# Moving part of the second-half layer-norm scaling from the vector engine to GpSimd, with the semaphores that hand the rows over

A Trainium2 kernel in raw Bass, reviewed for correctness before it was run.

## The reference

~~~python
import jax, jax.numpy as jnp
from jax import lax
import numpy as np
D_MODEL = 1024
BATCH = 1
SEQ = 512
DEPTH = 2
DEC_BATCH = 8
DEC_SEQ = 8
PAST_LEN = 4096
PAGE_SIZE = 128
POOL_WINDOWS = (2, 4, 8, 16)
POOL_GROUPS = 4
POOL_GW = D_MODEL // 16
POOL_W = POOL_GROUPS * POOL_GW
POOL_KEEP = max(POOL_WINDOWS) - 1
MLA_HEADS = 8
QK_NOPE = D_MODEL // 16
QK_ROPE = D_MODEL // 32
V_HEAD = D_MODEL // 16
Q_LORA = 3 * D_MODEL // 8
KV_LORA = D_MODEL // 4
ROPE_THETA = 10000.0
MLA_SCALE = (QK_NOPE + QK_ROPE) ** -0.5
Q_BLOCK = 128
GM_CHUNK = 128
GM_GROUPS = 4
GM_GC = D_MODEL // 16
GM_W = GM_GROUPS * GM_GC
D_FF = ((8 * D_MODEL // 3 + 255) // 256) * 256
CONV_W = 3
N_GATES = 3
IN_SIZES = (POOL_W, Q_LORA, KV_LORA, QK_ROPE, GM_W, GM_W, N_GATES * D_MODEL)
IN_COLS = sum(IN_SIZES)
IN_SPLITS = tuple(int(v) for v in np.cumsum(IN_SIZES)[:-1])
ALPHA = (2.0 * DEPTH) ** 0.25
BETA = (8.0 * DEPTH) ** -0.25
RMS_EPS = 1e-6
LN_EPS = 1e-5
kernel_name = "hybrid_pool_mla_gmlp_deepnorm_step"
def rmsnorm(x, g):
    xf = x.astype(jnp.float32)
    y = xf * lax.rsqrt(jnp.mean(xf * xf, axis=-1, keepdims=True) + RMS_EPS)
    return (y * g).astype(x.dtype)
def layernorm(x, g, b):
    xf = x.astype(jnp.float32)
    mu = jnp.mean(xf, axis=-1, keepdims=True)
    xc = xf - mu
    var = jnp.mean(xc * xc, axis=-1, keepdims=True)
    return (xc * lax.rsqrt(var + LN_EPS) * g + b).astype(x.dtype)
def rope(x, pos):
    half = x.shape[-1] // 2
    inv = ROPE_THETA ** (-jnp.arange(half, dtype=jnp.float32) / half)
    ang = pos.astype(jnp.float32)[:, None] * inv[None, :]
    cos = jnp.cos(ang)[:, None, :]
    sin = jnp.sin(ang)[:, None, :]
    x1 = x[..., :half].astype(jnp.float32)
    x2 = x[..., half:].astype(jnp.float32)
    return jnp.concatenate([x1 * cos - x2 * sin, x1 * sin + x2 * cos], axis=-1).astype(x.dtype)
def pool_mix(z_pre, z, pos, pool_w, pool_scale):
    B, T, _ = z.shape
    P = z_pre.shape[1]
    ext = jnp.concatenate([z_pre.astype(z.dtype), z], axis=1)
    ef = ext.astype(jnp.float32)
    c = jnp.pad(jnp.cumsum(ef, axis=1), ((0, 0), (1, 0), (0, 0)))
    means = []
    for gi, w in enumerate(POOL_WINDOWS):
        sl = slice(gi * POOL_GW, (gi + 1) * POOL_GW)
        s = c[:, P + 1:P + 1 + T, sl] - c[:, P + 1 - w:P + 1 - w + T, sl]
        cnt = jnp.minimum(pos + 1, w).astype(jnp.float32)[None, :, None]
        means.append(s / cnt)
    d = (jnp.concatenate(means, axis=-1) - ef[:, P:]).astype(z.dtype)
    d = d.reshape(B, T, POOL_GROUPS, POOL_GW)
    y = jnp.einsum("btgc,gcd->btgd", d, pool_w).reshape(B, T, POOL_W) * pool_scale
    return y, ext[:, -POOL_KEEP:]
def mla_attend(q_lat, q_pe, q_pos, ckv, kpe, k_pos):
    s = (jnp.einsum("bqhc,bkc->bhqk", q_lat, ckv, preferred_element_type=jnp.float32)
         + jnp.einsum("bqhr,bkr->bhqk", q_pe, kpe, preferred_element_type=jnp.float32)) * MLA_SCALE
    s = jnp.where(k_pos[None, None, None, :] <= q_pos[None, None, :, None], s, -jnp.inf)
    p = jax.nn.softmax(s, axis=-1).astype(ckv.dtype)
    return jnp.einsum("bhqk,bkc->bqhc", p, ckv)
def prompt_attend(q_lat, q_pe, ckv, kpe, pos):
    B, S = q_lat.shape[0], q_lat.shape[1]
    nb = S // Q_BLOCK
    qlb = q_lat.reshape(B, nb, Q_BLOCK, MLA_HEADS, KV_LORA).swapaxes(0, 1)
    qpb = q_pe.reshape(B, nb, Q_BLOCK, MLA_HEADS, QK_ROPE).swapaxes(0, 1)
    posb = pos.reshape(nb, Q_BLOCK)
    def blk(args):
        ql, qp, qpos = args
        return mla_attend(ql, qp, qpos, ckv, kpe, pos)
    o = lax.map(blk, (qlb, qpb, posb))
    return o.swapaxes(0, 1).reshape(B, S, MLA_HEADS, KV_LORA)
def sample_attend(q_lat, q_pe, ckv, kpe, q_pos, ckv_past, kpe_past):
    keys_c = jnp.concatenate([ckv_past.astype(ckv.dtype), ckv], axis=1)
    keys_r = jnp.concatenate([kpe_past.astype(kpe.dtype), kpe], axis=1)
    k_pos = jnp.arange(keys_c.shape[1], dtype=jnp.int32)
    return mla_attend(q_lat, q_pe, q_pos, keys_c, keys_r, k_pos)
def gmlp_mix(u, v, v_g, v_b, w_s, b_s):
    B, T, _ = u.shape
    vn = layernorm(v, v_g, v_b)
    L = min(T, GM_CHUNK)
    nc = T // L
    ws = jnp.tril(w_s[:, :L, :L])
    vc = vn.reshape(B, nc, L, GM_GROUPS, GM_GC)
    s = jnp.einsum("gts,bnsgc->bntgc", ws, vc) + b_s[:, :L].T[None, None, :, :, None]
    return u * s.reshape(B, T, GM_W), vn
def token_mixer(h, pos, pool_pre, attend, lw):
    B, T, _ = h.shape
    z = h @ lw["w_in"]
    a_in, cq, ckv, kr, u, v, g = jnp.split(z, IN_SPLITS, axis=-1)
    ya, pool_tail = pool_mix(pool_pre, a_in, pos, lw["pool_w"], lw["pool_scale"])
    ya = ya @ lw["w_pool_out"]
    cq = rmsnorm(cq, lw["q_norm_g"])
    q = (cq @ lw["w_uq"]).reshape(B, T, MLA_HEADS, QK_NOPE + QK_ROPE)
    q_pe = rope(q[..., QK_NOPE:], pos)
    q_lat = jnp.einsum("bthn,chn->bthc", q[..., :QK_NOPE], lw["w_uk"])
    ckv = rmsnorm(ckv, lw["kv_norm_g"])
    kpe = rope(kr[:, :, None, :], pos)[:, :, 0, :]
    o_lat = attend(q_lat, q_pe, ckv, kpe)
    yb = jnp.einsum("bthc,chv->bthv", o_lat, lw["w_uv"]).reshape(B, T, MLA_HEADS * V_HEAD)
    yb = yb @ lw["w_mla_out"]
    yc, v_rows = gmlp_mix(u, v, lw["v_norm_g"], lw["v_norm_b"], lw["w_spatial"], lw["b_spatial"])
    yc = yc @ lw["w_gmlp_out"]
    gates = jax.nn.sigmoid(g.reshape(B, T, N_GATES, D_MODEL).astype(jnp.float32)).astype(h.dtype)
    m = gates[:, :, 0] * ya + gates[:, :, 1] * yb + gates[:, :, 2] * yc
    return m @ lw["w_out"], (ckv, kpe, pool_tail, v_rows)
def conv_ffn(h, prefix, w_up, conv_w, conv_b, w_down):
    a = h @ w_up
    T = a.shape[1]
    ext = jnp.concatenate([prefix.astype(a.dtype), a], axis=1)
    c = conv_b + conv_w[0] * ext[:, 0:T]
    for k in range(1, CONV_W):
        c = c + conv_w[k] * ext[:, k:k + T]
    gate, up = jnp.split(c, 2, axis=-1)
    y = (jax.nn.silu(gate) * up) @ w_down
    return y, ext[:, -(CONV_W - 1):]
def setup_inputs(seed: int = 0) -> dict:
    key = jax.random.key(seed)
    ks = iter(jax.random.split(key, 40))
    f32 = jnp.float32
    n_pages = PAST_LEN // PAGE_SIZE
    n_used = DEC_BATCH * n_pages
    n_pool = n_used + n_used // 4
    def nrm(shape, scale):
        return jax.random.normal(next(ks), shape, f32) * scale
    def gain(shape):
        return 1.0 + 0.1 * jax.random.normal(next(ks), shape, f32)
    x_prompt = nrm((BATCH, SEQ, D_MODEL), 1.0)
    x_sample = nrm((DEC_BATCH, DEC_SEQ, D_MODEL), 1.0)
    cache_ckv = nrm((DEPTH, n_pool, PAGE_SIZE, KV_LORA), 1.0)
    cache_kpe = nrm((DEPTH, n_pool, PAGE_SIZE, QK_ROPE), 1.0)
    state_pool = nrm((DEPTH, DEC_BATCH, POOL_KEEP, POOL_W), 1.0)
    state_ffn = nrm((DEPTH, DEC_BATCH, CONV_W - 1, 2 * D_FF), 1.0)
    perm = jax.random.permutation(next(ks), n_pool)
    page_table = perm[:n_used].reshape(DEC_BATCH, n_pages).astype(jnp.int32)
    return {
        "x_prompt": x_prompt,
        "x_sample": x_sample,
        "cache_ckv": cache_ckv,
        "cache_kpe": cache_kpe,
        "state_pool": state_pool,
        "state_ffn": state_ffn,
        "page_table": page_table,
        "w_in": nrm((DEPTH, D_MODEL, IN_COLS), D_MODEL ** -0.5),
        "pool_w": nrm((DEPTH, POOL_GROUPS, POOL_GW, POOL_GW), POOL_GW ** -0.5),
        "pool_scale": gain((DEPTH, POOL_W)),
        "w_pool_out": nrm((DEPTH, POOL_W, D_MODEL), POOL_W ** -0.5),
        "q_norm_g": gain((DEPTH, Q_LORA)),
        "w_uq": nrm((DEPTH, Q_LORA, MLA_HEADS * (QK_NOPE + QK_ROPE)), Q_LORA ** -0.5),
        "kv_norm_g": gain((DEPTH, KV_LORA)),
        "w_uk": nrm((DEPTH, KV_LORA, MLA_HEADS, QK_NOPE), KV_LORA ** -0.5),
        "w_uv": nrm((DEPTH, KV_LORA, MLA_HEADS, V_HEAD), KV_LORA ** -0.5),
        "w_mla_out": nrm((DEPTH, MLA_HEADS * V_HEAD, D_MODEL), (MLA_HEADS * V_HEAD) ** -0.5),
        "v_norm_g": gain((DEPTH, GM_W)),
        "v_norm_b": nrm((DEPTH, GM_W), 0.02),
        "w_spatial": nrm((DEPTH, GM_GROUPS, GM_CHUNK, GM_CHUNK), GM_CHUNK ** -0.5),
        "b_spatial": gain((DEPTH, GM_GROUPS, GM_CHUNK)),
        "w_gmlp_out": nrm((DEPTH, GM_W, D_MODEL), GM_W ** -0.5),
        "w_out": nrm((DEPTH, D_MODEL, D_MODEL), BETA * D_MODEL ** -0.5),
        "ln1_g": gain((DEPTH, D_MODEL)),
        "ln1_b": nrm((DEPTH, D_MODEL), 0.02),
        "w_up": nrm((DEPTH, D_MODEL, 2 * D_FF), D_MODEL ** -0.5),
        "conv_w": nrm((DEPTH, CONV_W, 2 * D_FF), CONV_W ** -0.5),
        "conv_b": nrm((DEPTH, 2 * D_FF), 0.02),
        "w_down": nrm((DEPTH, D_FF, D_MODEL), BETA * D_FF ** -0.5),
        "ln2_g": gain((DEPTH, D_MODEL)),
        "ln2_b": nrm((DEPTH, D_MODEL), 0.02),
    }
def reference(x_prompt, x_sample, cache_ckv, cache_kpe, state_pool, state_ffn, page_table,
              w_in, pool_w, pool_scale, w_pool_out, q_norm_g, w_uq, kv_norm_g, w_uk, w_uv,
              w_mla_out, v_norm_g, v_norm_b, w_spatial, b_spatial, w_gmlp_out, w_out,
              ln1_g, ln1_b, w_up, conv_w, conv_b, w_down, ln2_g, ln2_b):
    B, S, _ = x_prompt.shape
    DB, T, _ = x_sample.shape
    ps = cache_ckv.shape[2]
    n_pages = page_table.shape[1]
    past = n_pages * ps
    pos_p = jnp.arange(S, dtype=jnp.int32)
    pos_s = past + jnp.arange(T, dtype=jnp.int32)
    xp, xs = x_prompt, x_sample
    ckv_p_l, kpe_p_l, ckv_s_l, kpe_s_l = [], [], [], []
    pool_p_l, pool_s_l, ffn_p_l, ffn_s_l, gv_s_l = [], [], [], [], []
    for l in range(DEPTH):
        lw = {"w_in": w_in[l], "pool_w": pool_w[l], "pool_scale": pool_scale[l],
              "w_pool_out": w_pool_out[l], "q_norm_g": q_norm_g[l], "w_uq": w_uq[l],
              "kv_norm_g": kv_norm_g[l], "w_uk": w_uk[l], "w_uv": w_uv[l],
              "w_mla_out": w_mla_out[l], "v_norm_g": v_norm_g[l], "v_norm_b": v_norm_b[l],
              "w_spatial": w_spatial[l], "b_spatial": b_spatial[l],
              "w_gmlp_out": w_gmlp_out[l], "w_out": w_out[l]}
        mix_p, (ckv_p, kpe_p, tail_p, _) = token_mixer(
            xp, pos_p, jnp.zeros((B, POOL_KEEP, POOL_W), xp.dtype),
            lambda ql, qp, c, k: prompt_attend(ql, qp, c, k, pos_p), lw)
        xp = layernorm(ALPHA * xp + mix_p, ln1_g[l], ln1_b[l])
        ffn_p, conv_tail_p = conv_ffn(xp, jnp.zeros((B, CONV_W - 1, 2 * D_FF), xp.dtype),
                                      w_up[l], conv_w[l], conv_b[l], w_down[l])
        xp = layernorm(ALPHA * xp + ffn_p, ln2_g[l], ln2_b[l])
        ckv_past = cache_ckv[l, page_table].reshape(DB, past, KV_LORA)
        kpe_past = cache_kpe[l, page_table].reshape(DB, past, QK_ROPE)
        mix_s, (ckv_s, kpe_s, tail_s, v_s) = token_mixer(
            xs, pos_s, state_pool[l],
            lambda ql, qp, c, k: sample_attend(ql, qp, c, k, pos_s, ckv_past, kpe_past), lw)
        xs = layernorm(ALPHA * xs + mix_s, ln1_g[l], ln1_b[l])
        ffn_s, conv_tail_s = conv_ffn(xs, state_ffn[l], w_up[l], conv_w[l], conv_b[l], w_down[l])
        xs = layernorm(ALPHA * xs + ffn_s, ln2_g[l], ln2_b[l])
        ckv_p_l.append(ckv_p)
        kpe_p_l.append(kpe_p)
        ckv_s_l.append(ckv_s)
        kpe_s_l.append(kpe_s)
        pool_p_l.append(tail_p)
        pool_s_l.append(tail_s)
        ffn_p_l.append(conv_tail_p)
        ffn_s_l.append(conv_tail_s)
        gv_s_l.append(v_s)
    n_new_pages = (B * S) // ps
    new_ckv_prompt = jnp.stack(ckv_p_l).reshape(DEPTH, n_new_pages, ps, KV_LORA)
    new_kpe_prompt = jnp.stack(kpe_p_l).reshape(DEPTH, n_new_pages, ps, QK_ROPE)
    new_ckv_sample = jnp.stack(ckv_s_l)
    new_kpe_sample = jnp.stack(kpe_s_l)
    new_pool_prompt = jnp.stack(pool_p_l)
    new_pool_sample = jnp.stack(pool_s_l)
    new_ffn_prompt = jnp.stack(ffn_p_l)
    new_ffn_sample = jnp.stack(ffn_s_l)
    new_gmlp_v_sample = jnp.stack(gv_s_l)
    return (xp, xs, new_ckv_prompt, new_kpe_prompt, new_ckv_sample, new_kpe_sample,
            new_pool_prompt, new_pool_sample, new_ffn_prompt, new_ffn_sample, new_gmlp_v_sample)
_drawn_inputs = setup_inputs
def setup_inputs(seed=0):
    import zlib
    import numpy as np
    out = dict(_drawn_inputs(seed))
    spreads = {}
    factors = {'cache_ckv': 8.0, 'cache_kpe': 8.0, 'q_norm_g': 8.0, 'v_norm_b': 3.007, 'conv_b': 6.681}
    for name, (base, spread) in spreads.items():
        noise = np.random.default_rng([zlib.crc32(name.encode()), seed]).standard_normal(out[name].shape)
        drawn = base * np.exp(spread * noise) if base else spread * noise
        out[name] = __import__('jax').numpy.asarray(drawn.astype(out[name].dtype))
    for name, factor in factors.items():
        out[name] = (out[name] * factor).astype(out[name].dtype)
    return out
~~~

## The kernel before

This version passed the check below.

Parts that the change does not touch are left out, as marked.

~~~python
from contextlib import ExitStack
import concourse.bass as bass
from concourse import mybir
F32 = mybir.dt.float32
F32R = mybir.dt.float32r
I32 = mybir.dt.int32
ALU = mybir.AluOpType
ACT = mybir.ActivationFunctionType
AX = mybir.AxisListType
P = 128
D = 1024
DT = D // P
SEQ = 512
DB, DS = 8, 8
NS = DB * DS
T = SEQ + NS
HT = T // 2
DEPTH = 2
PAGES = 32
WINDOWS = (2, 4, 8, 16)
KEEP = max(WINDOWS) - 1
HEADS, NOPE, ROPE, VH = 8, 64, 32, 64
QL, KL = 384, 256
QT, KT = QL // P, KL // P
FF = 2816
FT = FF // P
FH = FT // 2
SCALE = float((NOPE + ROPE) ** -0.5)
ALPHA = float((2.0 * DEPTH) ** 0.25)
RMS_EPS, LN_EPS = 1e-6, 1e-5
NEG = -1.0e30
KR0 = 256 + QL + KL
UV0 = KR0 + ROPE
GATE0 = UV0 + 512
EXTP = KEEP + SEQ
EXTS = KEEP + DS
EXT = EXTP + DB * EXTS
CVP, CVS = 2 + SEQ, 2 + DS
CV = CVP + DB * CVS
GP = 2
NG = PAGES // GP
NQ = 4
NU2 = DB * NG // NQ
HP = P // 2
ROPE_AT = (0, 2, 1, 3)
ROW = 2 * KL + HP
KEYS_AT = ROW
FROW = ROW + 4 * P
W_IN, W_UQ, W_MIX, W_OUT, W_FFN = 0, 12, 14, 46, 54
W_HALF = 2 * FH + DT
NW = W_FFN + 2 * W_HALF
UW = FH * P
WSTEP = 128
IN_FIRST = (0, 1, 2, 3, 4, 10)
UP_FIRST = (0, 2, 4)
U_INA, U_IN, U_UQ, U_MIX, U_OUT, U_UPA = 0, 6, 18, 20, 52, 68
U_FFN, U_DOWN = (74, 104), (96, 126)
NU = 142
M_INA, M_IN, M_UQ, M_MIX, M_OUT, M_UPA = 0, 3, 9, 12, 36, 44
M_FFN, M_DOWN = (47, 62), (58, 73)
NM = 81
def _slots(u):
    if u < U_IN:
        return ((0, 0), (1, 1), (4, 2), (0, 3), (1, 0), (4, 1))[u]
    if U_IN <= u < U_IN + 2:
        return (u % 2, 2 + u % 2)
    if U_FFN[0] <= u < U_FFN[0] + 2:
        return (2 + u % 2, 2 + u % 2)
    if U_OUT <= u < U_UPA:
        return (u % 4, u % 4)
    if U_UPA <= u < U_FFN[0]:
        return ((0, 0), (1, 1), (2, 2), (3, 3), (0, 0), (1, 1))[u - U_UPA]
    if u >= U_DOWN[1]:
        n = u - U_DOWN[1]
        return ((0, 0), (1, 1), (5, 6 if n == 2 else 4), (6, 7 if n == 3 else 5))[n % 4]
    return (u % 2, u % 2)
RAW_OF = [_slots(u)[0] for u in range(NU)] * DEPTH
SPLIT_OF = [_slots(u)[1] for u in range(NU)] * DEPTH
LANDING = [RAW_OF[:u + 1].count(RAW_OF[u]) for u in range(DEPTH * NU)]
RAW_BEFORE = [max([v for v in range(u) if RAW_OF[v] == RAW_OF[u]], default=None) for u in range(DEPTH * NU)]
C_PS, C_QG, C_KG, C_VG, C_VB, C_1G, C_1B, C_2G, C_2B = 0, 2, 5, 7, 9, 11, 19, 27, 35
C_CW, C_CB = 43, 43 + 3 * 2 * FT
NPAR = C_CB + 2 * FT
N_STORES = 7
B_SP, B_WS, B_PW, B_BS, B_BD = 0, 2 * DB * KEEP, 2 * DB * KEEP + 512, 2 * DB * KEEP + 768, 2 * DB * KEEP + 1024
BRANCH_W = B_BD + 4 * NS
N_MEET = 1
CONST_COLS = [("ident", 128), ("rot", 128), ("cos", T), ("sin", T), ("triu", 128), ("cmask", 128),
              ("two_i", 64), ("bmask", 64), ("ones", 128), ("sel", 512), ("swap", 128),
              ("ramp", 32), ("invw", 2), ("maskn", 256), ("pmod", 1), ("rmask", 3)]
CONST_W = sum(n for _, n in CONST_COLS)
def build(nc, x_t, x_save, cache_wide, page_table, branch_in, w_uk, w_ukt, w_uv, state_ffn_t, params,
# ... lines 93 to 95 left out
    with ctx:
        TB = T * 4
# ... lines 98 to 116 left out
        X = at("X", [P, DT, T], F32, r_x)
        XS2 = at("XS2", [P, DT, 2, T], F32R, r_xs)
        XH, XL = XS2[:, :, 0, :], XS2[:, :, 1, :]
        LSQ = at("LS2", [P, DT, 2, T], F32, r_xs)[:, :, 1, :]
        Z = at("Z", [P, 10, T], F32, r_z)
        CQH = at("CQH", [P, QT, T], F32R, r_xs)
        CQL = at("CQL", [P, QT, T], F32R, r_xs + 3 * TB)
        QR = at("QR", [P, 2, T], F32, r_xs + 6 * TB)
        ROT = at("ROT", [P, 3, T], F32, r_xs + 8 * TB)
        QNH = at("QNH", [P, 4, T], F32R, r_m)
        QNL = at("QNL", [P, 4, T], F32R, r_m + 4 * TB)
        QPE = at("QPE", [P, 2, T], F32, r_m + 8 * TB)
        KPF = at("KPF", [P, T], F32, r_m + 10 * TB)
        o = r_m + 11 * TB
        QS = at("QS", [P, 4, NS], F32, o); o += 4 * NS * 4
        CKS = at("CKS", [P, KT, NS], F32, o); o += KT * NS * 4
        VN = at("VN", [NS, KL], F32, o); o += KL * 4
        CKH = at("CKH", [P, KT, T], F32R, o); o += KT * TB
        CKL = at("CKL", [P, KT, T], F32R, o); o += KT * TB
        QSPZ1 = at("QSPZ1", [P, 512], F32, o); o += 2048
        assert o <= r_m + 17 * TB
        OAC = at("OAC", [P, DB, KL], F32, r_m + 17 * TB)
        o = r_m
        SQ = at("SQ", [P, 3, T], F32, o); o += 3 * TB
        T2 = at("T2", [P, 2, EXT], F32, o); o += 2 * EXT * 4
        RS = at("RS", [P, 3, T], F32, o); o += 3 * TB
        VT = at("VT", [P, 5, 256], F32, o); o += 5120
        WST = at("WST", [P, 4, P], F32, o); o += 2048
        BDW = at("BDW", [NS, 4, NS], F32, o); o += 1024
        T1 = at("T1", [P, 2, EXT], F32, o); o += 2 * EXT * 4
        EX = at("EX", [P, 2, EXT], F32, o); o += 2 * EXT * 4
        o = max(o, r_m + 17 * TB)
        BRI = at("BRI", [P, BRANCH_W], F32, o); o += BRANCH_W * 4
        assert o <= r_m + 2 * FH * TB
        SQV = at("SQV", [P, 2, T], F32, o); o += 2 * TB
        assert o <= r_m + 2 * FH * TB
        DD = at("DD", [P, 2, T], F32, r_t)
        YA = at("YA", [P, 2, T], F32, r_y)
        YC = at("YC", [P, 2, T], F32, r_y + 2 * TB)
        YL = at("YL", [P, 4, T], F32R, r_y)
        OLS = at("OLS", [P, KT, 512], F32, r_m)
        WUK2 = at("WUK2", [P, KT, 512], F32, r_q)
        WUKT = at("WUKT", [P, 4, KL], F32, r_q + 4096)
        KNH = at("KNH", [P, 4, SEQ], F32R, r_q)
        QSF = at("QSF", [P, KT, 512], F32, r_q + 8192)
        QSPZ0 = at("QSPZ0", [P, 512], F32, r_q + 12288)
        WUV = at("WUV", [P, KT, 512], F32, r_q + 14336)
        QSP = (QSPZ0, QSPZ1)
        RAW = [at(f"RAW{n}", [P, NQ, FROW], F32, o) for n, o in
               enumerate((r_x, r_w, r_xs, r_xs + NQ * FROW * 4))]
        assert NQ * FROW * 4 <= DT * TB and 2 * NQ * FROW * 4 <= 2 * DT * TB
        o = r_w + NQ * FROW * 4
        KNL = at("KNL", [P, 4, SEQ], F32R, o); o += 8192
        PP = at("PP", [P, 2, SEQ], F32, o); o += 4096
        QSR = at("QSR", [P, KT, 512], F32, o); o += 4096
# ... lines 172 to 174 left out
        PT = at("PT", [P, 4, P], F32, o); o += 2048
        assert o <= r_z + 11 * TB
        DG = at("DG", [P, DB, NS], F32, r_t)
        PRB = at("PRB", [P, 512], F32, r_t)
        o = r_t + 2048
        NMX = at("NMX", [P, DB, 5], F32, o); o += DB * 5 * 4
        SU = at("SU", [P, DB, 4], F32, o); o += DB * 16
        AL = at("AL", [P, DB, 4], F32, o); o += DB * 16
        LR = at("LR", [P, DB], F32, o); o += DB * 4
        MXI = at("MXI", [P, 4], F32, o); o += 16
        SUI = at("SUI", [P, 4], F32, o); o += 16
        CMB = at("CMB", [P, 2, DB], F32, o); o += 2 * DB * 4
        CDF = at("CDF", [P, 2, DB], F32, o); o += 2 * DB * 4
        CEX = at("CEX", [P, 2, DB], F32, o); o += 2 * DB * 4
        CWT = at("CWT", [P, 2, DB], F32, o); o += 2 * DB * 4
        VT8 = at("VT8", [P, 4, 512], F32, r_m + 11 * TB + (4 + KT) * NS * 4 + KL * 4)
        WUKH = at("WUKH", [P, KT, 512], F32R, r_z)
        WUKL = at("WUKL", [P, KT, 512], F32R, r_z + 6 * TB)
        WUVL = at("WUVL", [P, KT, 512], F32R, r_z + 4096)
        WUVH = at("WUVH", [P, KT, 512], F32R, r_z + 8 * TB)
        MAX = at("MAX", [P, 2, 16, 2], F32, r_t + 4096)
        SUM = at("SUM", [P, 2, 16, 2], F32, r_t + 4096 + 256)
        YBH = at("YBH", [P, 4, T], F32R, r_z)
        YBL = at("YBL", [P, 4, T], F32R, r_z + 4 * TB)
        SIG = at("SIG", [P, 3, T], F32, r_z + 8 * TB)
        YH = at("YH", [P, 4, T], F32R, r_q)
        MX = at("MX", [P, T], F32, r_q + 4 * TB)
        MT = at("MT", [P, T], F32, r_q + 5 * TB)
        MH = at("MH", [P, DT, T], F32R, r_m)
        ML = at("ML", [P, DT, T], F32R, r_m + DT * TB)
        XS = at("XS", [P, T], F32, r_q)
        RN = at("RN", [P, T], F32, r_q + TB)
        SS = at("SS", [P, T], F32, r_q + 2 * TB)
        SFT = at("SFT", [P, 2 * FT, 16], F32, r_z + 22528)
        o = r_z
        EB = at("EB", [P, 2, CV], F32, o); o += 2 * CV * 4
        CC = at("CC", [P, 2, CV], F32, o); o += 2 * CV * 4
        SL = at("SL", [P, CV], F32, o); o += CV * 4
        HX = at("HX", [P, T], F32, o); o += TB
        STASH = at("STASH", [P, 6, HT], F32, o); o += 6 * HT * 4
        assert o <= r_z + 22528
        TAIL = at("TAIL", [P, 2 * FH, 18], F32, r_t)
        HH = at("HH", [P, FH, T], F32R, r_m)
        HL = at("HL", [P, FH, T], F32R, r_m + FH * TB)
        WS = [at(f"WS{n}", [P, UW if n in (0, 1, 5, 6) else D], F32, o) for n, o in
              enumerate((r_w, r_w + 3 * UW * 4, r_m + 16 * TB, r_m + 16 * TB + D * 4, r_t, r_q + 3 * TB, r_q + 3 * TB + UW * 4))]
        WH = [at(f"WH{n}", [P, D if n in (2, 3) else UW], F32R, o) for n, o in
              enumerate((r_w + UW * 4, r_w + 4 * UW * 4, r_y, r_q + 8192, r_z, r_z + 2 * UW * 4,
                         r_xs, r_xs + 2 * UW * 4))]
        WL = [at(f"WL{n}", [P, D if n in (2, 3) else UW], F32R, o) for n, o in
              enumerate((r_w + 2 * UW * 4, r_w + 5 * UW * 4, r_y + D * 4, r_q + 8192 + D * 4,
                         r_z + UW * 4, r_z + 3 * UW * 4, r_xs + UW * 4, r_xs + 3 * UW * 4))]
        CST = at("CST", [P, CONST_W], F32, r_c)
        PARS = at("PARS", [P, DEPTH * NPAR], F32, r_p)
        IDXS = at("IDXS", [P, 2, DB * NG], I32, r_i)
        PTB = at("PTB", [P, DB * PAGES], I32, r_z + 3 * TB)
        PTF = at("PTF", [P, 2, DB * NG], F32, r_z + 3 * TB + 1024)
        SPL = BRI[:, B_SP:B_WS].rearrange("p (i n) -> p i n", i=2)
        WSN = BRI[:, B_WS:B_PW].rearrange("p (g t) -> p g t", g=4)
        PWB = BRI[:, B_PW:B_BS].rearrange("p (i d) -> p i d", i=2)
        BDI = BRI[0:NS, B_BD:BRANCH_W].rearrange("p (g t) -> p g t", g=4)
        BSP = BRI[:, B_BS:B_BD].rearrange("p (i t) -> p i t", i=2)
        col, C = 0, {}
        for name, n in CONST_COLS:
            C[name] = CST[:, col:col + n]
            col += n
        KPZ1 = at("KPZ1", [P, SEQ], F32, r_m + 17 * TB + DB * KL * 4)
        assert DB * KL * 4 + SEQ * 4 <= 5 * TB
        KPZ = (KPF, KPZ1)
        PS = ctx.enter_context(nc.psum_tensor("PS", [P, 8, 512], F32))
        CREDIT = {
            "mm_done0": 1, "mm_done1": 1, "mm_free0": 1, "mm_free1": 1,
            "pv_mm": 3, "o_acc": 1,
            "e_free0": 1, "e_free1": 1,
        }
        S = {}
        for names in (
                "w_landed0 w_landed1 w_landed2 w_landed3 w_landed4 w_landed5 w_landed6 w_hi w_lo",
                "mm_done0 mm_done1 mm_free0 mm_free1",
                "met_pe met_act met_dve past",
                "consts params table x_in0 x_in1 x_in2 x_in3 x_in_b x_hi x_saved y_stored "
                "stored",
                "n_xs n_sum n_xc n_sq n_sqs n_ss n_var n_std n_xn n_x n_hi n_lo",
                "br_in z_ev v_sum v_centred v_sq v_ss v_var v_std v_scaled v_norm v_turned vt",
                "q_sq q_ss q_var q_std kv_sq kv_ss kv_var kv_std q_lat kv_lat",
                "mask dd ya_mm ya tl sp_mm yc_bias yc",
                "wuk_in wuv_in cq_hi cq_lo ck_hi ck_lo kr_rot rot_read kpe qn_hi qr rq_mm rq_ev qpe vn_mm "
                "qs_mm qs_even qs_odd qsp_mm",
                "g_landed0 g_landed1 g_landed2 g_landed3 qs_turned",
                "in_mm in_max in_exp in_turned in_pt in_pv in_set in_set_odd s_mm s_max s_exp p_turned "
                "pt_ev pv_mm o_acc cmb sw_mm cdf cex dg ol_mm ols",
                "wuk2_in pre_hi pre_lo kn_mm kn_hi kn_lo v_mm v_even v_odd",
                "a_s_mm a_max a_exp a_scaled a_turned a_pt0 a_pt1 a_pv yb_hi yb_lo",
                "xr_hi xr_lo y_hi y_lo m_sum m_hi m_lo",
                "sf_in e_prefix0 e_prefix1 e_free0 e_free1 c_ready silu h_ready h_hi h_lo",
        ):
            for name in names.split():
                S[name] = ctx.enter_context(nc.semaphore("s_" + name))
        def past(e):
            e.sem_inc(S["past"], 1)
        def raw_of(u):
            return RAW[u % 4]
        def score_bank(u):
            return 2 * (u % 2)
        def score_banks(u):
            return PS[:, score_bank(u):score_bank(u) + 2, 0:256]
# ... lines 281 to 285 left out
        def meet(e, mine, l, k):
# ... lines 287 to 289 left out
            past(e)
        def half_of(half):
            return slice(half * HT, (half + 1) * HT)
        def param(l, c):
            return PARS[:, l * NPAR + c:l * NPAR + c + 1]
        def ln(n, half, k=DT):
# ... lines 296 to 310 left out
        def _(sp):
# ... lines 312 to 330 left out
            for l in range(DEPTH):
                for a in range(1 if l == 0 else 0, 6):
                    if a == 2 and l > 0:
                        sp.wait_ge(S["stored"], l * N_STORES * 16)
                        past(sp)
                    fetch(l, U_INA + a, W_IN + IN_FIRST[a], D)
                    if l == 0 and a in (3, 4):
                        k = slice(4 * (a - 3), 4 * (a - 2))
                        sp.dma_start(X[:, k, HT:T], x_t[:, k, HT:T]).then_inc(S["x_in_b"], 16)
# ... lines 340 to 371 left out
            for half in range(2):
                for c in range(4):
                    k = slice(2 * c, 2 * c + 2)
                    sp.wait_ge(S["n_x"], ln(2 * DEPTH - 1, half, 2 * c + 2))
                    sp.dma_start(o_y[:, k, half_of(half)], X[:, k, half_of(half)]).then_inc(S["y_stored"], 16)
            sp.wait_ge(S["y_stored"], 128)
        @block.gpsimd
        def _(pool):
            for name, n in CREDIT.items():
                pool.sem_inc(S[name], n)
            def norm(l, n, m0):
                def sum_up(half, k):
                    u = 8 * half + k
                    pool.wait_ge(S[f"mm_free{u % 2}"], CREDIT[f"mm_free{u % 2}"] + l * NM + m0 + u // 2 + 1)
                    if k == 0:
                        return
                    h = half_of(half)
                    pool.tensor_tensor(XS[:, h], X[:, 0, h] if k == 1 else XS[:, h], X[:, k, h], ALU.add)
                    ins = pool.drain()
                    if k == (DT - 1, DT - 2)[half]:
                        ins.then_inc(S["n_xs"], 1)
                def sum_squares(half, k):
                    pool.wait_ge(S["n_sq"], ln(n, half, k + 1))
                    h = half_of(half)
                    pool.tensor_tensor(SS[:, h], LSQ[:, 0, h] if k == 1 else SS[:, h], LSQ[:, k, h], ALU.add)
                    ins = pool.drain()
                    if k == (DT - 1, DT - 3)[half]:
                        ins.then_inc(S["n_sqs"], 1)
                def add_bias(half, k):
                    pool.wait_ge(S["n_lo"], ln(n + 1, half, k + 1))
                    h = half_of(half)
                    pool.tensor_scalar(X[:, k, h], X[:, k, h], param(l, (C_1B, C_2B)[n % 2] + k), None, ALU.add)\
                        .then_inc(S["n_x"], 1)
                last = n == 2 * DEPTH - 1
                for k in range(DT):
                    sum_up(0, k)
                for k in range(1, DT):
                    sum_squares(0, k)
                for k in range(DT - 1):
                    sum_up(1, k)
                if not last:
                    for k in range(1, DT - 2):
                        sum_squares(1, k)
                    for half in range(2):
                        for k in range(DT):
                            add_bias(half, k)
                            if n % 2 == 1 and k % 4 == 3:
                                pool.wait_ge(S["n_x"], ln(n, half, k + 1))
                                ks = slice(k - 3, k + 1)
                                pool.dma_start(x_save[:, ks, half_of(half)], X[:, ks, half_of(half)])\
                                    .then_inc(S["x_saved"], 16)
            for l in range(DEPTH):
                for u in range(NU2):
                    b, j = u // 4, u % 4
                    if u == 0 and l == 0:
                        pool.wait_ge(S["mask"], 1)
                        pool.wait_ge(S["n_lo"], ln(0, 1))
                    if u == 0 and l > 0:
                        pool.wait_ge(S["x_saved"], 64 * l)
                    if u == 1:
                        pool.wait_ge(S["mm_done0"], CREDIT["mm_done0"] + l * NM + M_UQ + 2)
                        pool.wait_ge(S["w_lo"], l * NU + U_UQ + 2)
                    if u == 2:
                        for other in ("met_pe", "met_act", "met_dve"):
                            pool.wait_ge(S[other], l * N_MEET + 1)
                    if u >= 4:
                        pool.wait_ge(S["pv_mm"], CREDIT["pv_mm"] + l * NU2 + u - 3)
                    past(pool)
                    for q in range(NQ):
                        g = b * NG + NQ * j + q
                        pool.indirect_dma_start(
                            raw_of(u)[:, q, :], None, cache_wide.rearrange("l n c -> (l n) c"),
                            bass.IndirectOffsetOnAxis(ap=IDXS[:, l, g:g + 1], axis=0))\
                            .then_inc(S[f"g_landed{u % 4}"], 16)
                for n in range(4):
                    pool.wait_ge(S[f"g_landed{n}"], 16 * NQ * landings(l, NU2 - 4 + n))
                past(pool)
                norm(l, 2 * l, M_OUT)
                norm(l, 2 * l + 1, M_DOWN[1])
        @block.scalar
        def _(act):
# ... lines 453 to 469 left out
            def squares(n, half, ks):
                h = half_of(half)
                for k in ks:
                    act.wait_ge(S["n_xc"], ln(n, half, k + 1))
                    nc.scalar.activation(LSQ[:, k, h], X[:, k, h], ACT.Square).then_inc(S["n_sq"], 1)
            def deviation_root(n, half):
                h = half_of(half)
                act.wait_ge(S["n_var"], 2 * n + half + 1)
                nc.scalar.activation(RN[:, h], RN[:, h], ACT.Sqrt).then_inc(S["n_std"], 1)
            def normal_hi(n, half, ks):
                h, b0 = half_of(half), (C_1B, C_2B)[n % 2]
                for k in ks:
                    if n < 0:
                        act.wait_ge(S["x_in_b"], 32)
                        copy(XH[:, k, h], X[:, k, h]).then_inc(S["x_hi"], 1)
                        continue
                    act.wait_ge(S["n_xn"], ln(n, half, k + 1))
                    if n == 2 * DEPTH - 1:
                        nc.scalar.activation(X[:, k, h], X[:, k, h], ACT.Identity,
                                             bias=param(n // 2, b0 + k)).then_inc(S["n_x"], 1)
                    else:
                        nc.scalar.activation(XH[:, k, h], X[:, k, h], ACT.Identity,
                                             bias=param(n // 2, b0 + k)).then_inc(S["n_hi"], 1)
            def half_passes(l, n, u0, m0, width):
                for u in range(16):
                    act.wait_ge(S[f"mm_done{u % 2}"], CREDIT[f"mm_done{u % 2}"] + l * NM + m0 + u // 2 + 1)
                    nxt = l * NU + u0 + u + 4
                    if nxt < DEPTH * NU:
                        if u == 15:
                            act.wait_ge(S["w_lo"], l * NU + u0 + 16)
                        if n % 2 == 1 and u == 2:
                            act.wait_ge(S["h_lo"], (l + 1) * 2 * FH)
                        weight_hi(nxt, width if u < 12 else D)
# ... lines 503 to 542 left out
            for l in range(DEPTH):
# ... lines 544 to 562 left out
                for m in range(12):
# ... lines 564 to 578 left out
                    if m == 4:
                        nc.scalar.activation(SQ[:, :, :], Z[:, 0:3, :], ACT.Square).then_inc(S["q_sq"], 1)
                    if m == 5:
                        act.wait_ge(S["v_var"], l + 1)
                        nc.scalar.activation(RS[:, 2, :], RS[:, 2, :], ACT.Sqrt).then_inc(S["v_std"], 1)
                        act.wait_ge(S["q_var"], l + 1)
                        nc.scalar.activation(RS[:, 0, :], RS[:, 0, :], ACT.Sqrt).then_inc(S["q_std"], 1)
                    if m == 6:
                        act.wait_ge(S["v_scaled"], l + 1)
                        for i in range(2):
                            ins = nc.scalar.activation(Z[:, 8 + i, :], Z[:, 8 + i, :], ACT.Identity,
                                                       bias=param(l, C_VB + i),
                                                       scale=param(l, C_VG + i))
                        ins.then_inc(S["v_norm"], 1)
                    if m == 7:
                        act.wait_ge(S["v_turned"], l + 1)
# ... lines 595 to 600 left out
                    if m == 8:
                        nc.scalar.activation(SQV[:, :, :], Z[:, 3:5, :], ACT.Square).then_inc(S["kv_sq"], 1)
                    if m == 9:
                        act.wait_ge(S["kv_var"], l + 1)
                        nc.scalar.activation(RS[:, 1, :], RS[:, 1, :], ACT.Sqrt).then_inc(S["kv_std"], 1)
                    if m == 10:
                        act.wait_ge(S["tl"], l + 1)
# ... lines 608 to 612 left out
                        nc.scalar.activation(h2(YA[:, 0, :]), pair(3), ACT.Copy, scale=param(l, C_PS))\
                            .then_inc(S["ya"], 1)
                act.wait_ge(S["q_lat"], l * 3 + 3)
                for k in range(QT):
                    copy(CQH[:, k, :], Z[:, k, :]).then_inc(S["cq_hi"], 1)
# ... lines 618 to 630 left out
                def prompt_keys(i):
                    act.wait_ge(S["kn_mm"], l * 4 + i + 1)
                    copy(KNH[:, i, :], PS[:, (0, 1, 4, 5)[i], :]).then_inc(S["kn_hi"], 1)
                act.wait_ge(S["kv_lat"], l + 1)
                act.dma_start(o_ckv[bass.ds(l, 1)].rearrange("o p c t -> p (o c) t"), Z[:, 3:5, :])\
                    .then_inc(S["stored"], 16)
# ... lines 637 to 665 left out
                for ct in range(KT):
                    dst = QSF[:, ct, :].rearrange("p (b i e t) -> p i e b t", b=DB, i=4, e=2)[:, :, 0, :, :]
                    ins = copy(dst, PS[:, 4, ct * 256:(ct + 1) * 256].rearrange("p (i b t) -> p i b t", i=4, b=DB))
                ins.then_inc(S["qs_even"], 1)
                act.wait_ge(S["wuv_in"], (l + 1) * 16)
                copy(WUVH[:, :, :], WUV[:, :, :]).then_inc(S["pre_hi"], 1)
# ... lines 672 to 685 left out
                for e in range(2):
                    half = slice(64 * e, 64 * e + 64)
                    ins = copy(OAC[half, 4 + e:7 + e:2, :], PS[half, 6, :].rearrange("p (t c) -> p t c", t=2))
                ins.then_inc(S["in_set_odd"], 1)
                act.wait_ge(S["v_mm"], l * 5 + 4)
                copy(VT8[:, 0, :], PS[:, 2, :]).then_inc(S["v_even"], 1)
# ... lines 692 to 850 left out
        def _(pe):
# ... lines 852 to 929 left out
            for l in range(DEPTH):
                first_halves(l, 2 * l - 1, U_INA, M_INA, (l - 1, M_DOWN[1]))
                for m in range(12):
# ... lines 933 to 942 left out
                    if m == 5:
                        pe.wait_ge(S["q_sq"], l + 1)
                        sum_over_features(4, [SQ[:, k, :] for k in range(3)]).then_inc(S["q_ss"], 1)
                    if m == 7:
                        pe.wait_ge(S["v_norm"], l + 1)
                        pe.wait_ge(S["q_var"], l + 1)
                        for tt in range(4):
                            for i in range(2):
# ... lines 951 to 970 left out
                    if m == 9:
                        pe.wait_ge(S["kv_sq"], l + 1)
                        pe.wait_ge(S["yc_bias"], l + 1)
                        sum_over_features(6, [SQV[:, k, :] for k in range(2)]).then_inc(S["kv_ss"], 1)
                    if m == 10:
                        pe.wait_ge(S["z_ev"], l * 16 + 14)
# ... lines 977 to 980 left out
                        pe.wait_ge(S["dd"], l * 2 + 2)
                        pe.wait_ge(S["kv_var"], l + 1)
                        for h in range(2):
                            mm = pe.matmul(PS[:, 6 + h, 0:HT], PWB[:, 0, :], DD[:, 0, h * HT:(h + 1) * HT],
# ... lines 985 to 1149 left out
                for u in range(NU2):
                    v = u // 2
                    if u % 2 == 0 and u >= 1:
                        prompt_scores(v)
                        turn_probs(u - 1)
# ... lines 1155 to 1192 left out
                def mix_tile(i, first=False):
                    u, m = U_MIX + 4 * i, M_MIX + 3 * i
                    for g in range(3):
                        tile_of(l, u + g, g % 2, m + g // 2, g % 2, DT, of(XH), of(XL),
                                parts="xr_lo", before=l * DT, among=(0, swap_sums) if first and g == 1 else None)
                        if first and g == 1:
                            sample_outputs()
                        if first and g == 2:
                            sample_values()
                    pe.wait_ge(S["y_lo"], l + 1)
                    for m1, par, k0, kts, yh, yl in ((1, 1, 0, 2, of(YH), of(YL)), (2, 0, 2, 4, of(YBH), of(YBL)),
                                                     (2, 1, 6, 2, of(YH, 2), of(YL, 2))):
                        if first and k0 == 2:
                            pe.wait_ge(S["yb_lo"], (l + 1) * 17)
                        tile_of(l, u + 3, 1, m + m1, par, kts, yh, yl,
# ... lines 1208 to 1214 left out
                for hf in range(2):
                    first = 2 * len(UP_FIRST) if hf == 0 else 0
                    for j in range(first):
                        for par in range(2):
# ... lines 1219 to 1234 left out
        def _(dve):
            def lo(out, x, hi):
                return dve.tensor_tensor(out, x, hi.bitcast(F32), ALU.subtract)
            def weight_lo(u, width=D):
                dve.wait_ge(S["w_hi"], u + 1)
                lo(WL[SPLIT_OF[u]][:, 0:width], WS[RAW_OF[u]][:, 0:width], WH[SPLIT_OF[u]][:, 0:width])\
                    .then_inc(S["w_lo"], 1)
            def weight_lo_in_loop(u, par, width=D):
                dve.wait_ge(S["w_hi"], u + 1)
                lo(WL[par][:, 0:width], WS[par][:, 0:width], WH[par][:, 0:width]).then_inc(S["w_lo"], 1)
            def centre(n, half, ks):
                h = half_of(half)
                for k in ks:
                    dve.wait_ge(S["n_sum"], 2 * n + half + 1)
                    dve.scalar_tensor_tensor(out=X[:, k, h], in0=PS[:, 4 + half, 0:HT], scalar=-1.0 / D,
                                             in1=X[:, k, h], op0=ALU.mult, op1=ALU.add).then_inc(S["n_xc"], 1)
            def variance(n, half):
                dve.wait_ge(S["n_ss"], 2 * n + half + 1)
                dve.tensor_scalar(RN[:, half_of(half)], PS[:, 6 + half, 0:HT], 1.0 / D, LN_EPS, ALU.mult, ALU.add)\
                    .then_inc(S["n_var"], 1)
            def inverse_root(n, half):
                dve.wait_ge(S["n_std"], 2 * n + half + 1)
                dve.reciprocal(RN[:, half_of(half)], RN[:, half_of(half)])
                dve.drain()
            def scaled(n, half, k):
                if n < 0:
                    return
                h = half_of(half)
                dve.scalar_tensor_tensor(out=X[:, k, h], in0=X[:, k, h], scalar=param(n // 2, (C_1G, C_2G)[n % 2] + k),
                                         in1=RN[:, h], op0=ALU.mult, op1=ALU.mult).then_inc(S["n_xn"], 1)
            def normal_lo(n, half, k):
                if n == 2 * DEPTH - 1:
                    return
                if n < 0:
                    split_in(half, k)
                    return
                h = half_of(half)
                dve.wait_ge(S["n_hi"], ln(n, half, k + 1))
                dve.scalar_tensor_tensor(out=XL[:, k, h], in0=X[:, k, h], scalar=param(n // 2, (C_1B, C_2B)[n % 2] + k),
                                         in1=XH[:, k, h].bitcast(F32), op0=ALU.add, op1=ALU.subtract).then_inc(S["n_lo"], 1)
            def half_passes(l, n, u0, m0, width, residual):
                for u in range(16):
                    par, half, k = u % 2, u // 8, u % 8
                    dve.wait_ge(S[f"mm_done{par}"], CREDIT[f"mm_done{par}"] + l * NM + m0 + u // 2 + 1)
                    x = X[:, k, half_of(half)]
                    dve.scalar_tensor_tensor(out=x, in0=x, scalar=residual, in1=PS[:, 2 * par + half, 0:HT],
                                             op0=ALU.mult, op1=ALU.add).then_inc(S[f"mm_free{par}"], 1)
                    if u == 11:
# ... lines 1283 to 1330 left out
            def split_in(half, k):
                h = half_of(half)
                dve.wait_ge(S["x_hi"], 8 * half + k + 1)
                lo(XL[:, k, h], X[:, k, h], XH[:, k, h]).then_inc(S["n_lo"], 1)
# ... lines 1335 to 1353 left out
            for l in range(DEPTH):
# ... lines 1355 to 1378 left out
                def deviation(i):
                    for e, src in ((0, T1), (1, T2)):
# ... lines 1381 to 1384 left out
                        ins = dve.scalar_tensor_tensor(
# ... lines 1386 to 1388 left out
                            op0=ALU.mult, op1=ALU.subtract)
                    ins.then_inc(S["dd"], 1)
                for m in range(11):
                    par = m % 2
# ... lines 1393 to 1395 left out
                    if m == 2:
                        dve.wait_ge(S["v_sum"], l + 1)
                        for i in range(2):
                            ins = dve.scalar_tensor_tensor(out=h2(Z[:, 8 + i, :]), in0=pair(2), scalar=-1.0 / 256,
                                                           in1=h2(Z[:, 8 + i, :]), op0=ALU.mult, op1=ALU.add)
                        ins.then_inc(S["v_centred"], 1)
                    if m == 4:
                        dve.wait_ge(S["v_ss"], l + 1)
                        mean_square(2, 3, 256, LN_EPS, "v_var")
                    if m == 5:
                        dve.wait_ge(S["mm_done1"], CREDIT["mm_done1"] + l * NM + M_IN + 3)
                        pool_tile(0, 1)
                        dve.wait_ge(S["q_ss"], l + 1)
                        mean_square(0, 2, QL, RMS_EPS, "q_var")
                        dve.wait_ge(S["v_std"], l + 1)
                        inverse(2)
                        for i in range(2):
                            ins = dve.tensor_tensor(Z[:, 8 + i, :], Z[:, 8 + i, :], RS[:, 2, :], ALU.mult)
                        ins.then_inc(S["v_scaled"], 1)
                    if m == 6:
                        dve.wait_ge(S["mm_done0"], CREDIT["mm_done0"] + l * NM + M_IN + 4)
                        pool_tile(1, 0)
                        dve.wait_ge(S["q_std"], l + 1)
                        inverse(0)
                    if m == 7:
                        for k in range(QT):
                            dve.scalar_tensor_tensor(out=Z[:, k, :], in0=Z[:, k, :], scalar=param(l, C_QG + k),
                                                     in1=RS[:, 0, :], op0=ALU.mult, op1=ALU.mult).then_inc(S["q_lat"], 1)
                        dve.tensor_tensor(T1[:, :, 1:EXT], EX[:, :, 1:EXT], EX[:, :, 0:EXT - 1], ALU.add)
                        dve.drain()
                        dve.tensor_tensor(T2[:, :, 3:EXT], T1[:, :, 3:EXT], T1[:, :, 1:EXT - 2], ALU.add)
                        dve.drain()
                    if m == 8:
# ... lines 1429 to 1441 left out
                        for i in range(2):
# ... lines 1443 to 1446 left out
                            ins = dve.tensor_tensor(YC[:, i, SEQ:T].rearrange("p (b t) -> p b t", t=DS),
                                                    PS[:, 6, i * NS:(i + 1) * NS].rearrange("p (b t) -> p b t", t=DS),
                                                    bias[:, :, 0:DS].to_broadcast([P, DB, DS]), ALU.add)
                        ins.then_inc(S["yc_bias"], 1)
                    if m == 9:
                        dve.drain()
                        for i in range(2):
                            ins = dve.tensor_copy(T1[:, i, 0:DB * KEEP].rearrange("p (b k) -> p b k", b=DB),
                                                  seqs(EX[:, i, EXTP:EXT], EXTS)[:, :, DS:EXTS])
                        ins.then_inc(S["tl"], 1)
                        dve.wait_ge(S["kv_ss"], l + 1)
                        mean_square(1, 3, KL, RMS_EPS, "kv_var")
                        dve.wait_ge(S["kv_std"], l + 1)
                        inverse(1)
                        for k in range(KT):
                            ins = dve.scalar_tensor_tensor(out=Z[:, 3 + k, :], in0=Z[:, 3 + k, :],
                                                           scalar=param(l, C_KG + k),
                                                           in1=RS[:, 1, :], op0=ALU.mult, op1=ALU.mult)
                        ins.then_inc(S["kv_lat"], 1)
                for k in range(QT):
                    dve.wait_ge(S["cq_hi"], l * QT + k + 1)
# ... lines 1468 to 1504 left out
                for ct in range(KT):
                    dst = QSF[:, ct, :].rearrange("p (b i e t) -> p i e b t", b=DB, i=4, e=2)[:, :, 1, :, :]
                    ins = dve.tensor_copy(dst, PS[:, 5, ct * 256:(ct + 1) * 256].rearrange("p (i b t) -> p i b t", i=4, b=DB))
                ins.then_inc(S["qs_odd"], 1)
                dve.wait_ge(S["vn_mm"], l + 1)
                dve.wait_ge(S["ck_lo"], l + 1)
# ... lines 1511 to 1806 left out
def _weight_units(w):
# ... lines 1808 to 1813 left out
    for l in range(DEPTH):
        w_in = w["w_in"][l]
        starts = [UV0 + 256, UV0 + 384, 256, 384, 512, 0, P, 256 + QL, 256 + QL + P, None, UV0, UV0 + P]
        for m, c0 in enumerate(starts):
            put(l, W_IN + m, np.tile(w_in[:, KR0:KR0 + ROPE], (1, 4)) if c0 is None else w_in[:, c0:c0 + P])
# ... lines 1819 to 1841 left out
def _branch_inputs(w):
    import numpy as np
    out = np.zeros((DEPTH, P, BRANCH_W), np.float32)
    for l in range(DEPTH):
        out[l, :, B_SP:B_WS] = _per_feature(w["state_pool"][l].reshape(DB * KEEP, 256)).reshape(P, -1)
        out[l, :, B_WS:B_PW] = w["w_spatial"][l].transpose(2, 0, 1).reshape(P, -1)
        for g in range(4):
# ... lines 1849 to 1852 left out
            out[l, 0:NS, B_BD + g * NS:B_BD + (g + 1) * NS] = np.tile(w["w_spatial"][l, g, 0:DS, 0:DS].T, (DB, DB))
# ... lines 1854 to 1875 left out
_INS = ["x_t", "cache_wide", "page_table", "branch_in", "w_uk", "w_ukt", "w_uv", "state_ffn_t",
        "params", "w_units", "consts"]
_OUTS = {"y": (P, DT, T), "ckv": (DEPTH, P, KT, T), "kpe": (DEPTH, ROPE, T), "pool_p": (DEPTH, P, 2, KEEP),
         "pool_s": (DEPTH, P, 2, DB * KEEP), "tail": (DEPTH, 2, P, 2 * FH, 18), "gv": (DEPTH, DB, DS, 256)}
def kernel(**inputs):
# ... lines 1881 to 1895 left out
    for name in _INS:
        a = np.ascontiguousarray(laid[name] if name in laid else w[name])
        arrays[f"in_{name}"] = a
        args.append(nc.dram_tensor(f"in_{name}", a.shape, mybir.dt.from_np(a.dtype), kind="ExternalInput").ap())
    for name, shape in _OUTS.items():
        args.append(nc.dram_tensor(f"out_{name}", shape, F32, kind="ExternalOutput").ap())
    args.insert(1, nc.dram_tensor("x_save", (P, DT, T), F32, kind="Internal").ap())
# ... lines 1903 to 1906 left out
~~~

## The change

The second half of each layer norm except the last splits its scale step between two engines. VectorE keeps rows 0 to 4, while GpSimd multiplies rows 5, 6 and 7 by the gain and the reciprocal deviation as soon as `n_rn` says the reciprocal is ready. VectorE waits for each GpSimd row on `n_xp` and passes it on through `n_xn`, so ScalarE's counts stay as they were. The aim is a shorter VectorE chain between the norm and the next matmuls.

~~~diff
--- before.py
+++ after.py
@@ -51,8 +51,9 @@
 NW = W_FFN + 2 * W_HALF
 UW = FH * P
 WSTEP = 128
 IN_FIRST = (0, 1, 2, 3, 4, 10)
+POOL_ROWS = (5, 6, 7)
 UP_FIRST = (0, 2, 4)
 U_INA, U_IN, U_UQ, U_MIX, U_OUT, U_UPA = 0, 6, 18, 20, 52, 68
 U_FFN, U_DOWN = (74, 104), (96, 126)
 NU = 142
@@ -255,9 +256,9 @@
                 "consts params table x_in0 x_in1 x_in2 x_in3 x_in_b x_hi x_saved y_stored "
                 "stored",
                 "n_xs n_sum n_xc n_sq n_sqs n_ss n_var n_std n_xn n_x n_hi n_lo",
                 "br_in z_ev v_sum v_centred v_sq v_ss v_var v_std v_scaled v_norm v_turned vt",
-                "q_sq q_ss q_var q_std kv_sq kv_ss kv_var kv_std q_lat kv_lat",
+                "n_rn n_xp q_sq q_ss q_var q_std kv_sq kv_ss kv_var kv_std q_lat kv_lat",
                 "mask dd ya_mm ya tl sp_mm yc_bias yc",
                 "wuk_in wuv_in cq_hi cq_lo ck_hi ck_lo kr_rot rot_read kpe qn_hi qr rq_mm rq_ev qpe vn_mm "
                 "qs_mm qs_even qs_odd qsp_mm",
                 "g_landed0 g_landed1 g_landed2 g_landed3 qs_turned",
@@ -396,8 +397,13 @@
                     pool.tensor_tensor(SS[:, h], LSQ[:, 0, h] if k == 1 else SS[:, h], LSQ[:, k, h], ALU.add)
                     ins = pool.drain()
                     if k == (DT - 1, DT - 3)[half]:
                         ins.then_inc(S["n_sqs"], 1)
+                def scale_rows(k):
+                    h = half_of(1)
+                    pool.tensor_scalar(X[:, k, h], X[:, k, h], param(l, (C_1G, C_2G)[n % 2] + k), None, ALU.mult)
+                    pool.drain()
+                    pool.tensor_tensor(X[:, k, h], X[:, k, h], RN[:, h], ALU.mult).then_inc(S["n_xp"], 1)
                 def add_bias(half, k):
                     pool.wait_ge(S["n_lo"], ln(n + 1, half, k + 1))
                     h = half_of(half)
                     pool.tensor_scalar(X[:, k, h], X[:, k, h], param(l, (C_1B, C_2B)[n % 2] + k), None, ALU.add)\
@@ -411,8 +417,11 @@
                     sum_up(1, k)
                 if not last:
                     for k in range(1, DT - 2):
                         sum_squares(1, k)
+                    pool.wait_ge(S["n_rn"], n + 1)
+                    for k in POOL_ROWS:
+                        scale_rows(k)
                     for half in range(2):
                         for k in range(DT):
                             add_bias(half, k)
                             if n % 2 == 1 and k % 4 == 3:
@@ -1254,11 +1263,17 @@
                     .then_inc(S["n_var"], 1)
             def inverse_root(n, half):
                 dve.wait_ge(S["n_std"], 2 * n + half + 1)
                 dve.reciprocal(RN[:, half_of(half)], RN[:, half_of(half)])
-                dve.drain()
+                ins = dve.drain()
+                if half == 1 and n < 2 * DEPTH - 1:
+                    ins.then_inc(S["n_rn"], 1)
             def scaled(n, half, k):
                 if n < 0:
+                    return
+                if half == 1 and n < 2 * DEPTH - 1 and k in POOL_ROWS:
+                    dve.wait_ge(S["n_xp"], n * len(POOL_ROWS) + POOL_ROWS.index(k) + 1)
+                    dve.sem_inc(S["n_xn"], 1)
                     return
                 h = half_of(half)
                 dve.scalar_tensor_tensor(out=X[:, k, h], in0=X[:, k, h], scalar=param(n // 2, (C_1G, C_2G)[n % 2] + k),
                                          in1=RN[:, h], op0=ALU.mult, op1=ALU.mult).then_inc(S["n_xn"], 1)
~~~

## The check

The check is the build for the chip, then a run in the instruction-level simulator with its race detector on. The run must end, and the outputs must be finite and agree with the reference within bounds. The ways it can end:

A. it passes
B. a data race: two accesses to the same memory (SBUF, PSUM or DRAM) that nothing orders, a PSUM bank conflict among them
C. a semaphore race: a wait that different increments can meet, or an increment or clear that is not ordered with a wait and can change what the wait sees
D. deadlock or hang: instructions wait on each other for ever, whether the build finds the cycle, the simulator stops, or the run times out
E. NaN or inf turns up in an output or on the way
F. wrong values: finite, but they differ from the reference by more than the check allows
G. a read of memory that was never written or still holds another tile's data, or an access out of bounds
H. the build refuses the kernel: no space, an operand or instruction that the hardware rules do not allow, or a check of the builder such as low-precision accumulation
I. the chip stops the program with an error

## The review, before the run

**Data in `X`, rows 5 to 7, half 1.** The earlier accesses are `centre` (VectorE write), `squares` (ScalarE read), and the PE and GpSimd sums. GpSimd now writes after `pool.wait_ge(S["n_rn"], n + 1)`. The chain is `n_xc`, `n_sq`, `n_ss`, `n_var`, `n_std`, the reciprocal, then the drain that carries `n_rn`. GpSimd itself waits for squares only up to row 5. Rows 6 and 7 must already be squared before PE can raise `n_ss`, so this is closed.

**Inside `scale_rows`.** The two instructions on one row have `pool.drain()` between them, and different rows do not overlap. The later `add_bias` waits for `n_lo`, which follows `n_xp` through VectorE and ScalarE.

**`RN`, half 1.** It is written by VectorE and ScalarE, and GpSimd reads it after `n_rn`, which sits on the drain behind the reciprocal. The next `variance` is on VectorE, which has waited for all three `n_xp` counts by then. `WUK2` and `WUKT` alias these bytes. Their load is not shown, but any wait on the full `n_xn`, `n_hi` or `n_lo` count includes the GpSimd reads.

**Counts.**
- Norms 0, 1 and 2 use the new path, and both sides exclude n = 3.
- `n_rn` rises once per norm against waits of 1, 2 and 3.
- `n_xp` rises three times per norm against waits 3n+1, 3n+2 and 3n+3.
- `n_xn` still gains eight per half, five from `scalar_tensor_tensor` and three from `sem_inc`.
- A call of `inverse_root` with n = -1 would shift `n_rn`. That call would already have inverted unwritten memory in the passing version.

**Deadlock.** Every GpSimd wait before `n_rn` belongs to work that the half-1 `n_ss` needs anyway. `add_bias` of half 0 is now later, but nothing shown before `n_rn` depends on it. No cycle was found.

**Numerics and build.** The order stays (X·gain)·RN in fp32. `param(l, …)` matches `n // 2`. All operands are in SBUF. The named semaphores go from 153 to 155.

**`n_xn`, the place that deserves the least trust.** Before the change, every increment came from a VectorE datapath instruction and fired on its completion, in FIFO order. Now rows 5 to 7 use `dve.wait_ge(S["n_xp"], …)` followed by `dve.sem_inc(S["n_xn"], 1)`. The Trainium skill's PSUM page says that semaphore ops run on the sequencer, which waits only for earlier instructions to be dispatched. A standalone increment is therefore no completion signal unless it rides on a drain or stands behind a wait or drain that covers the work.

With base B = `ln(n, 1, 0)`, ScalarE's row 4 waits for B+5. That value should mean stt rows 0 to 4. It can also be reached by stt rows 0 to 3 plus the `sem_inc` for row 5, with row 4's instruction still in flight.

`n_xp` does not close this. GpSimd starts from `n_rn`, which precedes all five VectorE rows. One GpSimd row is two 288-column instructions, so row 5 can be ready while VectorE is still on rows 0 to 4. ScalarE's `normal_hi` for row 4 could then read `X[:, 4, h]` before its scale has landed.

A `normal_lo(4)` between the two calls would order them through `n_hi`. The interleaving is in lines not shown, and a pipelined order would place at most an earlier row's `normal_lo` there. The visible rest of the kernel puts its compute signals on datapath instructions or drains. Its visible `sem_inc` calls are start credits and the never-awaited `past`.

A detector that treats all increments of one engine as ordered by program order would accept this. One that separates sequencer from datapath would report that different increments can meet the wait on `n_xn`. The outcome rests on that distinction, and the drains between dependent instructions of one engine suggest that the detector does model pipelining.

Chances: A 0.37, B 0.08, C 0.45, D 0.03, E 0.01, F 0.03, G 0.01, H 0.01, I 0.01.

Forecast: C

## The result

The version failed with a semaphore race.

~~~text
SemaphoreRace: Activation (I-2993) waits for semaphore $137 s_n_xn >= 13, which can be met by DVE (I-16095) (incremented it to 13) and also by DVE (I-16099) (incremented it to 14): on hardware the wait may pass after either.
~~~

## The repair

A later version passed the same check. Against the failing version:

~~~diff
--- before.py
+++ after.py
@@ -486,19 +486,22 @@
                 act.wait_ge(S["n_var"], 2 * n + half + 1)
                 nc.scalar.activation(RN[:, h], RN[:, h], ACT.Sqrt).then_inc(S["n_std"], 1)
             def normal_hi(n, half, ks):
                 h, b0 = half_of(half), (C_1B, C_2B)[n % 2]
                 for k in ks:
                     if n < 0:
                         act.wait_ge(S["x_in_b"], 32)
                         copy(XH[:, k, h], X[:, k, h]).then_inc(S["x_hi"], 1)
                         continue
-                    act.wait_ge(S["n_xn"], ln(n, half, k + 1))
+                    if half == 1 and n < 2 * DEPTH - 1 and k in POOL_ROWS:
+                        act.wait_ge(S["n_xp"], n * len(POOL_ROWS) + POOL_ROWS.index(k) + 1)
+                    else:
+                        act.wait_ge(S["n_xn"], ln(n, half, k + 1) - n * len(POOL_ROWS))
                     if n == 2 * DEPTH - 1:
                         nc.scalar.activation(X[:, k, h], X[:, k, h], ACT.Identity,
                                              bias=param(n // 2, b0 + k)).then_inc(S["n_x"], 1)
                     else:
                         nc.scalar.activation(XH[:, k, h], X[:, k, h], ACT.Identity,
                                              bias=param(n // 2, b0 + k)).then_inc(S["n_hi"], 1)
             def half_passes(l, n, u0, m0, width):
                 for u in range(16):
                     act.wait_ge(S[f"mm_done{u % 2}"], CREDIT[f"mm_done{u % 2}"] + l * NM + m0 + u // 2 + 1)
@@ -1265,20 +1268,18 @@
                 dve.wait_ge(S["n_std"], 2 * n + half + 1)
                 dve.reciprocal(RN[:, half_of(half)], RN[:, half_of(half)])
                 ins = dve.drain()
                 if half == 1 and n < 2 * DEPTH - 1:
                     ins.then_inc(S["n_rn"], 1)
             def scaled(n, half, k):
                 if n < 0:
                     return
                 if half == 1 and n < 2 * DEPTH - 1 and k in POOL_ROWS:
-                    dve.wait_ge(S["n_xp"], n * len(POOL_ROWS) + POOL_ROWS.index(k) + 1)
-                    dve.sem_inc(S["n_xn"], 1)
                     return
                 h = half_of(half)
                 dve.scalar_tensor_tensor(out=X[:, k, h], in0=X[:, k, h], scalar=param(n // 2, (C_1G, C_2G)[n % 2] + k),
                                          in1=RN[:, h], op0=ALU.mult, op1=ALU.mult).then_inc(S["n_xn"], 1)
             def normal_lo(n, half, k):
                 if n == 2 * DEPTH - 1:
                     return
                 if n < 0:
                     split_in(half, k)
~~~

## Which parts matter

Each of these was run through the same check:

- only the part of the repair at lines 495 to 495 (from `act.wait_ge(S["n_xn"], ln(n, half, k + 1))`) of the failing version: failed with a semaphore race, as before
- only the part of the repair at lines 1274 to 1275 (from `dve.wait_ge(S["n_xp"], n * len(POOL_ROWS) + POOL_ROWS.index(k) + 1)`) of the failing version: deadlocked ("DeadlockException: Deadlock detected! / simulate(): machine quiescent with 36 timeline(s) still parked — deadlock: /   core 0 I-1405: parked on SemWait { wait: SyncWait { sync_type: semaphore, id: 140, ant_name: Some("s_n_lo"), wait_mode: sem_ge_imm, wait_value: Some(30), wait_reg: None }, receive_overhead_ns: 35 }")

## Why

**The lines.** In `scaled`, VectorE handles a GpSimd row with `dve.wait_ge(S["n_xp"], n * len(POOL_ROWS) + POOL_ROWS.index(k) + 1)` and then `dve.sem_inc(S["n_xn"], 1)`. For the other rows, `n_xn` is raised by `.then_inc(S["n_xn"], 1)` on the `scalar_tensor_tensor` that does the scaling. One counter therefore has two kinds of increment from the same engine. One is tied to the completion of a datapath instruction, the other stands alone.

**The arithmetic.** `ln` is left out, but 16n + 8·half + k agrees with its uses and with both tool messages. ScalarE's `act.wait_ge(S["n_xn"], ln(n, half, k + 1))` asks for 13 at n = 0, half 1, k = 4. In program order the increment to 13 is row 4's multiply, and the increment to 14 is the `sem_inc` for row 5.

The tool names exactly these values: `s_n_xn >= 13` can be met by the increment to 13 "and also by" the increment to 14. The standalone increment is not ordered behind row 4's completion. It waits for `n_xp`, which GpSimd can raise any time after `n_rn`, and `n_rn` precedes all five VectorE rows of that half. Multiplies 0 to 3 of the half plus the `sem_inc` also make 13, and ScalarE would then read `X[:, 4, h]` with row 4's multiply unfinished.

In the version before, all eight increments of a half came from VectorE multiplies, and the same wait passed the check. Several increments on one semaphore are therefore not the fault. The unordered standalone increment is.

**The repair.** It has two parts, and neither is enough alone.

- The VectorE part deletes the wait and the `sem_inc`, so `n_xn` is raised only by multiplies. It gains 13 per norm for n = 0 to 2.
- The ScalarE part waits for `n_xp` on rows 5 to 7 of the second half of norms 0 to 2, and elsewhere subtracts `n * len(POOL_ROWS)` to match 13 per norm. Row 4 in the second half of norm 0 still waits for 13, now reached only by the thirteenth multiply.

With the ScalarE part alone, the `sem_inc` remains and row 4's wait is unchanged. That run failed with a semaphore race, as before.

With the VectorE part alone, `n_xn` stops at 13 after row 4 of norm 0. ScalarE's next wait in code order, for row 5, asks for 14. VectorE, which would raise it with norm 1's multiplies, comes first to `normal_lo` for row 5, which waits for `n_hi` from that same ScalarE step. The printed parked wait, `s_n_lo` at 30, fits: `add_bias(1, 5)` at n = 0 asks for `ln(1, 1, 6)` = 30. Which of the 36 parked timelines that instruction belongs to is not stated.

The repair cures the fault. Rows 5 to 7 of the split halves are signalled by the GpSimd multiply that writes them, and the others by the VectorE multiply that writes them. The dropped VectorE wait is not missed, since `normal_lo` for these rows waits for `n_hi`, which ScalarE raises after `n_xp`.

The GpSimd arithmetic in `scale_rows`, the `n_rn` signal on the drain and the row split are unchanged by the repair, and the repaired version passes with them.

**Not settled.** The order in which `scaled` and `normal_lo` are called is left out. The report implies that no `normal_lo` for row 4 separates the two increments. A smaller change, putting the increment on a VectorE drain, is plausible but not run.

## On a chip

It can do harm: the Trainium skill's PSUM page says a sequencer increment waits only until earlier instructions are dispatched, so ScalarE could form `XH` for row 4 from values not yet scaled. Whether the timing ever opens that window on a chip is not shown, since no run there is printed.

## The review in hindsight

The forecast was right and so was the cause. The deciding step was to ask what each increment of `n_xn` certifies: "A standalone increment is therefore no completion signal unless it rides on a drain or stands behind a wait or drain that covers the work." It then worked out that B+5 can be "reached by stt rows 0 to 3 plus the `sem_inc` for row 5". With B = 8 that is the 13 in the tool's message, for the same row.

It also closed the obvious excuse, that the wait on `n_xp` orders things, by noting that `n_rn` precedes all five VectorE rows. That is why `n_xp` does not order the two increments. It left open the interleaving with `normal_lo`, which depends on lines not printed, and whether the detector separates sequencer from datapath increments, and said so.

One point is softer than it reads: "the never-awaited `past`" can be checked only in the visible lines, and the body of `meet` is mostly left out. Nothing in the argument depends on it.

## What to carry to other kernels

When work moves to another engine, do not keep the old counter whole by adding a standalone `sem_inc` on the first engine with no wait or drain in front of it that covers that engine's own earlier instructions. Such an increment can overtake the completion of an instruction issued before it, and a count-based wait cannot tell the two apart. Let the consumer wait on the semaphore that the new producer's own instruction raises, and lower the counts on the old semaphore in the same change. The runs here show that removing the increment without moving the waits deadlocks, and moving the waits without removing it still races.
